# A change to a kernel

A Trainium2 kernel in Tile. Each change is traced through the code before it is run; then its result is given, and at the end why.

## The inputs

From the reference program:

~~~python
D_MODEL = 1024
BATCH = 1
SEQ = 1024
DEPTH = 1
D_ATTN = D_MODEL // 2
HEAD_DIM_A = 64
N_HEADS_A = D_ATTN // HEAD_DIM_A
DILATED_PAIRS = ((128, 1), (512, 4), (2048, 16))
D_REC = D_MODEL - D_ATTN
HGRN_EXPAND = 128
N_HEADS_R = D_REC // HGRN_EXPAND
HEAD_DIM_R = D_REC // N_HEADS_R
HGRN_CHUNK = 32
D_FORGET = N_HEADS_R * HGRN_EXPAND
D_IN = 3 * D_ATTN + 2 * D_FORGET + 2 * D_REC
N_EXPERTS = 32
TOP_K = 4
D_FF = D_MODEL
SWIGLU_LIMIT = 7.0
SWIGLU_ALPHA = 1.702
MOE_BLOCK = 128
EPS = 1e-6
kernel_name = "hymba_style_dilated_attn_hgrn2_moe_block"
_drawn_inputs = setup_inputs
def setup_inputs(seed: int = 0) -> dict:
    key = jax.random.key(seed)
    ks = jax.random.split(key, 20)
    def nrm(k, shape, scale):
        return jax.random.normal(k, shape, jnp.float32) * scale
    return {
        "x": nrm(ks[0], (BATCH, SEQ, D_MODEL), 1.0),
        "c": nrm(ks[1], (BATCH, D_MODEL), 1.0),
        "w_ada": nrm(ks[2], (DEPTH, D_MODEL, 6 * D_MODEL), 0.5 * D_MODEL ** -0.5),
        "b_ada": nrm(ks[3], (DEPTH, 6 * D_MODEL), 0.02),
        "g_pre_mix": 1.0 + nrm(ks[4], (DEPTH, D_MODEL), 0.05),
        "g_post_mix": 1.0 + nrm(ks[5], (DEPTH, D_MODEL), 0.05),
        "w_in": nrm(ks[6], (DEPTH, D_MODEL, D_IN), D_MODEL ** -0.5),
        "attn_norm_w": 1.0 + nrm(ks[7], (DEPTH, D_ATTN), 0.05),
        "hgrn_lb": nrm(ks[8], (DEPTH + 1, D_FORGET), 0.5),
        "hgrn_norm_w": 1.0 + nrm(ks[9], (DEPTH, D_REC), 0.05),
        "w_out": nrm(ks[10], (DEPTH, D_MODEL, D_MODEL), D_MODEL ** -0.5),
        "g_pre_ffn": 1.0 + nrm(ks[11], (DEPTH, D_MODEL), 0.05),
        "g_post_ffn": 1.0 + nrm(ks[12], (DEPTH, D_MODEL), 0.05),
        "w_router": nrm(ks[13], (DEPTH, D_MODEL, N_EXPERTS), D_MODEL ** -0.5),
        "b_router": nrm(ks[14], (DEPTH, N_EXPERTS), 0.01),
        "w_gu": nrm(ks[15], (DEPTH, N_EXPERTS, D_MODEL, 2 * D_FF), D_MODEL ** -0.5),
        "b_gu": nrm(ks[16], (DEPTH, N_EXPERTS, 2 * D_FF), 0.02),
        "w_down": nrm(ks[17], (DEPTH, N_EXPERTS, D_FF, D_MODEL), D_FF ** -0.5),
        "b_down": nrm(ks[18], (DEPTH, N_EXPERTS, D_MODEL), 0.02),
    }
def setup_inputs(seed=0):
    import zlib
    import numpy as np
    out = dict(_drawn_inputs(seed))
    spreads = {}
    factors = {'hgrn_lb': 2.836,
     'hgrn_norm_w': 2.939,
     'g_post_ffn': 4.264,
     'b_router': 2.699,
     'b_gu': 8.0,
     'b_down': 8.0}
    for name, (base, spread) in spreads.items():
        noise = np.random.default_rng([zlib.crc32(name.encode()), seed]).standard_normal(out[name].shape)
        drawn = base * np.exp(spread * noise) if base else spread * noise
        out[name] = __import__('jax').numpy.asarray(drawn.astype(out[name].dtype))
    for name, factor in factors.items():
        out[name] = (out[name] * factor).astype(out[name].dtype)
    return out
~~~

## The kernel

This version passes the check below. Parts that the changes do not touch are left out, as marked.

~~~python
from contextlib import ExitStack
from itertools import chain
import numpy as np
import concourse.bass as bass
import concourse.tile as tile
from concourse import mybir
from concourse.bass import ds
from concourse._compat import with_exitstack
F32 = mybir.dt.float32
F32R = mybir.dt.float32r
BF = mybir.dt.bfloat16
I32 = mybir.dt.int32
U32 = mybir.dt.uint32
AF = mybir.ActivationFunctionType
OP = mybir.AluOpType
AX = mybir.AxisListType
PSUM = bass.MemoryType.PSUM
DRAM = bass.MemoryType.DRAM
T, D, E, K, FF = 1024, 1024, 32, 4, 1024
NT, KT = T // 128, D // 128
HK = KT // 2
TRASH = 128
TROW = T + 128
CAPS = [352, 288, 256, 240, 224, 208, 200, 192, 180, 176, 164, 160, 152, 148, 144, 136] + [128] * 14 + [64] * 2
ROWS = 192
# ... lines 26 to 31 stand in the diff
    nc = tc.nc
    d = wk.tile([128, 128], F32, name="cdiff", tag="hf")
    nc.gpsimd.iota(d, pattern=[[1, 128]], base=0, channel_multiplier=-1,
                   allow_small_or_imprecise_dtypes=True)
    g.ident = cst.tile([128, 128], F32, name="ident")
    nc.vector.tensor_scalar(g.ident, d, 0.0, None, op0=OP.is_equal)
    g.fold = cm.tile([128, 32], F32, name="fold")
    nc.vector.tensor_add(g.fold, g.ident[:, 0:32], g.ident[:, 32:64])
    nc.vector.tensor_add(g.fold, g.fold, g.ident[:, 64:96])
    nc.vector.tensor_add(g.fold, g.fold, g.ident[:, 96:128])
    g.fold64 = cst.tile([128, 64], F32, name="fold64")
    nc.vector.tensor_add(g.fold64, g.ident[:, :64], g.ident[:, 64:])
    g.rows4 = cm.tile([4, 128], F32, name="rows4")
    nc.gpsimd.iota(g.rows4, pattern=[[1, 128]], base=0, channel_multiplier=-32,
                   allow_small_or_imprecise_dtypes=True)
    nc.vector.tensor_scalar(g.rows4, g.rows4, 0.0, None, op0=OP.is_equal)
    g.before = cm.tile([128, 128], BF, name="before")
    nc.vector.tensor_scalar(g.before, d, 0.0, None, op0=OP.is_gt)
    g.ones = cm.tile([128, 128], BF, name="ones")
    nc.vector.memset(g.ones, 1.0)
    g.iota32 = cst.tile([128, 32], F32, name="iota32")
    nc.gpsimd.iota(g.iota32, pattern=[[1, 32]], base=0, channel_multiplier=0,
                   allow_small_or_imprecise_dtypes=True)
    g.eoff = cm.tile([128, 32], F32, name="eoff")
    nc.gpsimd.iota(g.eoff, pattern=[[TROW, 32]], base=0, channel_multiplier=0,
                   allow_small_or_imprecise_dtypes=True)
    g.rev32 = cm.tile([128, 32], F32, name="rev32")
    nc.gpsimd.iota(g.rev32, pattern=[[-1, 32]], base=31, channel_multiplier=0,
                   allow_small_or_imprecise_dtypes=True)
    g.tok = cm.tile([128, NT], I32, name="tok")
    nc.gpsimd.iota(g.tok, pattern=[[128, NT]], base=0, channel_multiplier=1)
    g.ecol = cst.tile([64, 128], F32, name="ecol")
    g.ecol2 = cst.tile([64, 1], F32, name="ecol2")
    nc.gpsimd.iota(g.ecol2, pattern=[[0, 1]], base=0, channel_multiplier=1, allow_small_or_imprecise_dtypes=True)
    g.caps = cst.tile([64, E], F32, name="caps")
    k = 0
    while k < E:
        n = k
        while n < E and CAPS[n] == CAPS[k]:
            n += 1
        nc.gpsimd.memset(g.caps[:, k:n], float(CAPS[k]))
        k = n
    g.st8 = cst.tile([64, 8], F32, name="st8")
    nc.gpsimd.iota(g.st8, pattern=[[128, 8]], base=0, channel_multiplier=0, allow_small_or_imprecise_dtypes=True)
    for s in range(2):
        nc.gpsimd.iota(g.ecol[32 * s:32 * s + 32], pattern=[[0, 128]], base=0, channel_multiplier=1,
                       allow_small_or_imprecise_dtypes=True)
def moe_setup(g, tc, cst, wk, dram):
# ... lines 80 to 94 left out
    g.wr = cst.tile([128, KT, E], F32, name="wr")
# ... lines 96 to 104 left out
def moe_biases(g, tc, wp, wk):
    nc = tc.nc
    bg = wp.tile([64, 2 * FF], F32, name="bgraw", tag="raw")
# ... lines 108 to 111 left out
    nc.scalar.activation(g.bg, bg, AF.Copy)
    nc.vector.tensor_sub(g.bg[32:64], bg[32:64], g.bg[32:64].bitcast(F32))
def down_biases(g, tc, wk):
    nc = tc.nc
    raw = wk.tile([96, D], F32, name="bdraw", tag="pwl")
    for s in range(3):
        nc.scalar.dma_start(raw[32 * s:32 * s + 32], g.b_down[0])
    g.bd = wk.tile([96, D], F32R, name="bd", tag="wada")
    nc.vector.tensor_copy(g.bd, raw)
    nc.vector.tensor_sub(g.bd[64:96], raw[64:96], g.bd[64:96].bitcast(F32))
def router(g, tc, hT, sm, ps):
    nc = tc.nc
    p4 = ps.tile([128, 512], F32, name="pl4", tag="o")
    for kt in range(KT):
# ... lines 126 to 129 left out
    nc.scalar.activation(a4, p4[:, :128], AF.Copy)
# ... lines 131 to 133 left out
def router_consts(g, tc, cst, wk, sm, ps):
# ... lines 135 to 139 left out
    w = wk.tile([128, KT, 128], F32, name="shfw", tag="vt")
    nc.vector.tensor_copy(w, pt[:, :8, None].to_broadcast([128, KT, 128]))
# ... lines 142 to 184 left out
    for k in range(K):
        st = nc.gpsimd.indirect_dma_start(
            out=g.table[:, :], out_offset=bass.IndirectOffsetOnAxis(ap=di[:, k:k + 1], axis=0),
            in_=tk[:, k, :], in_offset=None)
        for o in g.scats:
            tc.declare_no_dep(st.ins, o, reason="each pair has its own row")
        g.scats.append(st.ins)
    nc.vector.tensor_copy(g.Msb, g.Msum)
    return oh, gate
def y_init(g, tc, t, oh, gate, sm, wk, ps):
    nc = tc.nc
    t2 = sm.tile([128, K, E], F32, name="tmp2")
    nc.vector.tensor_mul(t2, oh, gate[:, :, None].to_broadcast([128, K, E]))
    G = sm.tile([128, E], F32, name="G")
    nc.vector.tensor_reduce(G, t2.rearrange("p k e -> p e k"), AX.X, OP.add)
    g3 = sm.tile([128, 3, E], F32R, name="g3")
    nc.vector.tensor_copy(g3[:, 0], G)
    nc.vector.tensor_sub(g3[:, 1], G, g3[:, 0].bitcast(F32))
    nc.vector.tensor_copy(g3[:, 2], G)
    pt = ps.tile([128, 512], F32, name="pgt", tag="pa")
    nc.tensor.transpose(pt[:96, :128], g3.rearrange("p a e -> p (a e)").bitcast(F32), g.ident)
    gt = sm.tile([96, 128], F32R, name="gt")
    nc.vector.tensor_copy(gt, pt[:96, :128])
    yi = wk.tile([128, D], F32, name="yi", tag="vt")
    for hf in range(2):
        py = ps.tile([128, 512], F32, name="py", tag="pa")
        nc.tensor.matmul(py, gt, g.bd[:, hf * 512:(hf + 1) * 512], start=True, stop=True)
        nc.scalar.activation(yi[:, hf * 512:(hf + 1) * 512], py, AF.Copy)
    nc.scalar.dma_start(g.yacc[t * 128:(t + 1) * 128, :], yi)
def sort_experts(g, tc, cst, sm, ps):
    nc = tc.nc
    pc = ps.tile([128, 512], F32, name="pc", tag="o")
    nc.tensor.matmul(pc[:, :E], g.ones, g.Msb, start=True, stop=True)
    key = sm.tile([128, E], F32, name="key")
    nc.vector.scalar_tensor_tensor(key, pc[:, :E], 32.0, g.rev32, op0=OP.mult, op1=OP.add)
    g.ids = cst.tile([128, E], F32, name="ids")
    g.idi = cst.tile([128, E], U32, name="idi")
    g.srt = cst.tile([128, E], F32, name="srt")
    for r in range(4):
        s = slice(8 * r, 8 * r + 8)
        nc.vector.max(g.srt[:, s], key)
        nc.vector.max_index(g.idi[:, s], g.srt[:, s], key)
        if r < 3:
            k2 = sm.tile([128, E], F32, name=f"key{r}")
# ... lines 229 to 240 stand in the diff
        nc.tensor.matmul(out, xh[:, k0 + i, :], wh[:, i, :], start=start and i == 0, stop=False)
        nc.tensor.matmul(out, xl[:, k0 + i, :], wh[:, i, :], start=False, stop=False)
    for i in range(HK):
        nc.tensor.matmul(out, xh[:, k0 + i, :], wl[:, i, :], start=False, stop=stop and i == HK - 1)
def transpose_split(g, tc, src, th, tl, k0, n, ps):
    nc = tc.nc
    pt = ps.tile([128, 512], F32, name="pts", tag="tp")
    for a in range(n):
        nc.tensor.transpose(pt[:, a * 128:(a + 1) * 128], src[:, a * 128:(a + 1) * 128], g.ident)
    hv = th[:, k0:k0 + n, :].rearrange("p a b -> p (a b)")
    nc.scalar.activation(hv, pt[:, :n * 128], AF.Copy)
    nc.vector.tensor_sub(tl[:, k0:k0 + n, :].rearrange("p a b -> p (a b)"), pt[:, :n * 128], hv.bitcast(F32))
def load_gu(g, nc, raw, e, c, s):
    v = g.w_gu[0, ds(e, 1)].rearrange("o (k p) f -> (o p) k f", p=128)[:, s * HK:(s + 1) * HK]
    return [nc.sync.dma_start(raw[:, :, a * 256:(a + 1) * 256], v[:, :, a * FF + c * 256:a * FF + (c + 1) * 256])
            for a in range(2)]
def load_dn(g, nc, raw, e, c, s):
    v = g.w_down[0, ds(e, 1)].rearrange("o (k p) f -> (o p) k f", p=128)[:, s * HK:(s + 1) * HK]
    return [nc.sync.dma_start(raw, v[:, :, c * 512:(c + 1) * 512])]
def swiglu(nc, wk, p):
    n = p.shape[1] // 2
    gm = wk.tile([128, n], F32, name="gm", tag="gm")
    nc.vector.tensor_scalar_min(gm, p[:, :n], 7.0)
    lc = wk.tile([128, n], F32, name="lc", tag="lc")
    nc.vector.tensor_scalar(lc, p[:, n:], 7.0, -7.0, op0=OP.min, op1=OP.max)
    sg = wk.tile([128, n], F32, name="sg", tag="sga")
    nc.scalar.activation(sg, gm, AF.Sigmoid, scale=1.702)
    nc.vector.tensor_mul(gm, gm, sg)
    act = wk.tile([128, n], F32, name="act", tag="act")
    nc.vector.scalar_tensor_tensor(act, lc, 1.0, gm, op0=OP.add, op1=OP.mult)
    return act
class Expert:
    def __init__(self, g, tc, k, pools):
# ... lines 274 to 280 stand in the diff
            first = (self.g.scats[-1], self.g.gathered)[self.g.pieces]
# ... lines 282 to 288 stand in the diff
        if c == 0:
            self.y = [self.wk.tile([128, D], F32, name="y", tag="row") for _ in range(nb)]
        p = []
        for j in range(nb):
            if j % 2 == 0:
                pp = self.ps.tile([128, 2, 512], F32, name="pd", tag="mm")
            p.append(pp[:, j % 2])
        for s in range(2):
            wh, wl = self.piece(load_dn, c, s)
            for j, (o, r) in enumerate(self.blocks):
                for a, w in ((0, wh), (1, wh), (0, wl)):
                    for i in range(HK):
                        nc.tensor.matmul(p[j][:r], m(j, a, s * HK + i), w[:, i, :], start=s + a + i == 0 and w is wh,
                                         stop=s == 1 and w is wl and i == HK - 1)
            side()
        for j, (o, r) in enumerate(self.blocks):
            nc.scalar.activation(self.y[j][:r, c * 512:(c + 1) * 512], p[j][:r], AF.Copy,
                                 scale=self.tab[:r, j, 1:2].bitcast(F32))
        if c == 1:
            scatter_rows(self, self.y)
class Few(Expert):
    def prep(self):
        nc, g = self.tc.nc, self.g
        get_table(self)
        xg, = gather_rows(self)
        self.xh = self.wk.tile([128, KT, 128], F32R, name="xh", tag="xh")
        self.xl = self.wk.tile([128, KT, 128], F32R, name="xl", tag="xl")
        self.sel = self.sm.tile([64, 128], F32R, name="sel", bufs=2)
        nc.vector.tensor_scalar(self.sel, g.ecol, g.ids[:64, self.k:self.k + 1], None, op0=OP.is_equal)
        self.ah = self.wk.tile([128, KT, 128], F32R, name="ah", tag="ah")
        self.al = self.wk.tile([128, KT, 128], F32R, name="al", tag="al")
        for hf in range(2):
            yield
            transpose_split(g, self.tc, xg[:, hf * 512:(hf + 1) * 512], self.xh, self.xl, 4 * hf, 4, self.ps)
    def gu(self, c, side):
        nc, g = self.tc.nc, self.g
        p = self.ps.tile([128, 2, 512], F32, name="pg", tag="mm")[:, 0]
        for s in range(2):
            wh, wl = self.piece(load_gu, c, s)
            gemm3(nc, p, self.xh, self.xl, s * HK, wh, wl, s == 0, False)
            if s == 1:
                nc.tensor.matmul(p, self.sel, g.bg.rearrange("p (s f) -> p s f", s=2)[:, :, c * 256:(c + 1) * 256],
                                 start=False, stop=True)
            side()
        act = swiglu(nc, self.wk, p)
# ... lines 334 to 339 left out
class Half(Few):
    def prep(self):
# ... lines 342 to 344 left out
        self.x = self.wk.tile([128, KT, 2, 64], F32R, name="xs", tag="xh")
        self.sel = self.sm.tile([64, 128], F32R, name="sel", bufs=2)
        nc.vector.tensor_scalar(self.sel, g.ecol, g.ids[:64, self.k:self.k + 1], None, op0=OP.is_equal)
        self.a = self.wk.tile([128, KT, 2, 64], F32R, name="as", tag="ah")
        yield
        pt = self.ps.tile([128, 512], F32, name="pxs", tag="tp")
        for kt in range(KT):
            nc.tensor.transpose(pt[:, kt * 64:(kt + 1) * 64], xg[:64, kt * 128:(kt + 1) * 128], g.ident[:64, :64])
        self.parts(self.x, pt.rearrange("p (k n) -> p k n", k=KT))
    def parts(self, dst, src):
        nc = self.tc.nc
        nc.scalar.activation(dst[:, :, 0], src, AF.Copy)
        nc.vector.tensor_sub(dst[:, :, 1], src, dst[:, :, 0].bitcast(F32))
    def gemm(self, p, m, k0, wh, wl, start, stop):
        nc = self.tc.nc
        for i in range(HK):
            nc.tensor.matmul(p, m[:, k0 + i].rearrange("p a b -> p (a b)"), wh[:, i, :], start=start and i == 0,
                             stop=False, skip_group_check=True)
        for i in range(HK):
            nc.tensor.matmul(p[:64], m[:, k0 + i, 0], wl[:, i, :], start=False, stop=stop and i == HK - 1,
                             skip_group_check=True)
    def gu(self, c, side):
        nc, g = self.tc.nc, self.g
        p = self.ps.tile([128, 2, 512], F32, name="pgs", tag="mm")[:, 0]
        for s in range(2):
            wh, wl = self.piece(load_gu, c, s)
            self.gemm(p, self.x, s * HK, wh, wl, s == 0, False)
# ... lines 372 to 377 left out
        nc.scalar.activation(ev, p, AF.Copy)
# ... lines 379 to 387 left out
    def down(self, c, side):
# ... lines 389 to 392 left out
        for s in range(2):
            wh, wl = self.piece(load_dn, c, s)
            self.gemm(p, self.a, s * HK, wh, wl, s == 0, s == 1)
            side()
        nc.scalar.activation(self.y[0][:, c * 512:(c + 1) * 512], p, AF.Copy, scale=self.tab[:, 0, 1:2].bitcast(F32))
        if c == 1:
            for o in (0, 64):
                scatter(self, self.tab[:64, 0, 0:1], self.y[0][o:o + 64])
class Many(Expert):
    def prep(self):
        nc, g, n = self.tc.nc, self.g, self.n
        self.two = 2 * n <= 512
        get_table(self)
        self.x = self.wk.tile([128, KT, 2, n], F32R, name="xb", tag="xb")
        self.a = self.wk.tile([128, KT, 2, n], F32R, name="ab", tag="ab")
        rows = gather_rows(self)
        br = self.sm.tile([16, 128], F32, name="br", bufs=1)
        nc.gpsimd.dma_start(br, g.b_gu[0, ds(self.eg, 1)].rearrange("o (a f) -> (o a) f", f=128))
        for hf in range(2):
            for (o, r), xg in zip(self.blocks, rows):
                yield
                pt = self.ps.tile([128, 512], F32, name="pxb", tag="tp")
                for a in range(4):
                    k0 = (4 * hf + a) * 128
                    nc.tensor.transpose(pt[:, a * r:(a + 1) * r], xg[:r, k0:k0 + 128], g.ident[:r, :r])
                pv = pt[:, :4 * r].rearrange("p (a b) -> p a b", b=r)
                hv = self.x[:, 4 * hf:4 * hf + 4, 0, o:o + r]
                nc.scalar.activation(hv, pv, AF.Copy)
                nc.vector.tensor_sub(self.x[:, 4 * hf:4 * hf + 4, 1, o:o + r], pv, hv.bitcast(F32))
        yield
        pt = self.ps.tile([128, 512], F32, name="pbb", tag="tp")
        nc.tensor.transpose(pt[:, :16], br, g.ident[:16, :16])
        self.bias = self.sm.tile([128, 16], F32, name="bcol", bufs=2)
        nc.vector.tensor_copy(self.bias, pt[:, :16])
    def gemm(self, p, m, wh, wl, s, cols):
        nc, n = self.tc.nc, self.n
        hi, lo = [], []
        for i in range(HK):
            k = s * HK + i
            if self.two:
                hi.append((p[:, :2 * n], wh[:, i, cols], m[:, k].rearrange("p a b -> p (a b)")))
            else:
                hi.append((p[:, :n], wh[:, i, cols], m[:, k, 0]))
                hi.append((p[:, :n], wh[:, i, cols], m[:, k, 1]))
            lo.append((p[:, :n], wl[:, i, cols], m[:, k, 0]))
        seq = hi + lo if s == 0 else lo + hi
        for j, (o, w, x) in enumerate(seq):
            nc.tensor.matmul(o, w, x, start=s == 0 and j == 0, stop=s == 1 and j == len(seq) - 1,
                             skip_group_check=True)
    def gu(self, c, side):
# ... lines 443 to 449 stand in the diff
                    self.gemm(p[t][:, h], self.x, wh, wl, s, slice(c0, c0 + 128))
            side()
        gl = self.wk.tile([128, 2, 2, n], F32, name="gl", tag="gl")
        for t in range(2):
            for h in range(2):
                j = 8 * h + 2 * c + t
                src = p[t][:, h, n:2 * n] if self.two else p[t][:, h, :n]
                nc.scalar.activation(gl[:, t, h], src, AF.Identity, bias=self.bias[:, j:j + 1])
            if self.two:
                nc.vector.tensor_add(gl[:, t], gl[:, t], p[t][:, :, :n])
        sg = self.wk.tile([128, 2, n], F32, name="sgb", tag="sg")
        ft = slice(2 * c, 2 * c + 2)
        nc.vector.tensor_scalar_min(gl[:, :, 0], gl[:, :, 0], 7.0)
        nc.scalar.activation(sg, gl[:, :, 0], AF.Sigmoid, scale=1.702)
        nc.vector.tensor_scalar(gl[:, :, 1], gl[:, :, 1], 7.0, -7.0, op0=OP.min, op1=OP.max)
        nc.vector.tensor_mul(sg, sg, gl[:, :, 0])
        nc.vector.scalar_tensor_tensor(sg, gl[:, :, 1], 1.0, sg, op0=OP.add, op1=OP.mult)
        nc.scalar.activation(self.a[:, ft, 0], sg, AF.Copy)
        nc.vector.tensor_sub(self.a[:, ft, 1], sg, self.a[:, ft, 0].bitcast(F32))
    def down(self, c, side):
        nc, g, n = self.tc.nc, self.g, self.n
        if n >= ROWS and len(self.blocks) < 3:
            return self.down_rows(c, side, lambda j, a, kt: self.a[:, kt, a, 128 * j:128 * j + self.blocks[j][1]])
        if c == 0:
# ... lines 474 to 480 stand in the diff
        yt = self.wk.tile([128, 4, n], F32, name="yt", tag="gl")
        for t in range(2):
            ts = slice(2 * t, 2 * t + 2)
            if self.two:
                nc.scalar.activation(yt[:, ts], p[t][:, :, n:2 * n], AF.Copy)
                nc.vector.tensor_add(yt[:, ts], yt[:, ts], p[t][:, :, :n])
            else:
                nc.scalar.activation(yt[:, ts], p[t][:, :, :n], AF.Copy)
        def finish():
            for j, (o, r) in enumerate(self.blocks):
                yield
                pt = self.ps.tile([128, 512], F32, name="pyb", tag="tp")
                for t in range(4):
                    nc.tensor.transpose(pt[:r, t * 128:(t + 1) * 128], yt[:, t, o:o + r], g.ident)
                nc.scalar.activation(self.y[j][:r, c * 512:(c + 1) * 512], pt[:r, :], AF.Copy,
                                     scale=self.tab[:r, j, 1:2].bitcast(F32))
            if c == 1:
                scatter_rows(self, self.y)
        return finish()
def get_table(b):
    nc, g = b.tc.nc, b.g
    nb = (b.n + 127) // 128
    b.es = nc.sync.value_load(g.idi[0:1, b.k:b.k + 1], min_val=0, max_val=E - 1)
    b.eg = nc.gpsimd.value_load(g.idi[0:1, b.k:b.k + 1], min_val=0, max_val=E - 1)
    b.tab = g.cst.tile([128, 3, 2], I32, name="tab", bufs=3)
    q, e = (nc.gpsimd, b.eg) if g.gathered else (nc.sync, b.es)
    rows = g.table.rearrange("(e b p) w -> e p b w", e=E, p=128)[ds(e, 1), :, :nb, :]
    n = min(128, b.n)
    for o in range(0, 128, n):
        ld = q.dma_start(b.tab[o:o + n, :nb, :], rows[:, :n].rearrange("o p b w -> (o p) b w"))
        if g.gathered:
            b.tc.add_manual_dep(ld.ins, g.gathered.name, NOSYNC, reason="one expert's rows after the other's")
def gather_rows(b):
    nc, g = b.tc.nc, b.g
    out = []
    for j in range((b.n + 127) // 128):
        r = min(128, b.n - 128 * j)
        xg = b.wk.tile([128, D], F32, name="xg", tag="row")
        ga = nc.gpsimd.indirect_dma_start(
            out=xg[:r], out_offset=None, in_=g.hrows[:, :],
            in_offset=bass.IndirectOffsetOnAxis(ap=b.tab[:r, j, 0:1], axis=0))
        out.append(xg)
    g.gathered = ga.ins
    return out
def scatter(b, rows, y):
# ... lines 526 to 531 left out
class Side:
    def __init__(self):
        self.todo, self.now = [], 0
    def add(self, steps, wait=1):
        if steps is not None:
# ... lines 537 to 543 left out
    def step(self):
        if next(self.todo[0][0], self) is self:
            self.todo.pop(0)
    def until(self, steps):
        while any(x is steps for x, _ in self.todo):
            self.step()
def moe(g, tc, wp, wk, sm, ps):
    g.pieces, g.gathered = 0, None
    todo = [(Many if CAPS[k] > 128 else Few if CAPS[k] > 64 else Half)(g, tc, k, (wp, wk, sm, ps)) for k in ORDER]
# ... lines 553 to 558 left out
    moe_biases(g, tc, wp, wk)
# ... lines 560 to 592 left out
def rstd_sqrt(nc, sm, out, ssq, n, shape, name, bufs=None):
    kw = {} if bufs is None else {"bufs": bufs}
# ... lines 595 to 641 left out
def ada(g, tc, cst, wk, sm, ps, dram):
# ... lines 643 to 645 left out
    cs = wk.tile([8, 128], F32, name="cs", tag="oo")
    nc.scalar.activation(cs, cr, AF.Sigmoid)
    nc.vector.tensor_mul(cs, cs, cr)
    pt = ps.tile([128, 512], F32, name="pct", tag="tp")
    nc.tensor.transpose(pt[:, :8], cs, g.ident[:8, :8])
# ... lines 651 to 655 left out
def ada_group(g, tc, q, wk, sm, ps):
    nc = tc.nc
    for s in range(2):
        c0 = q * 2048 + s * 1024
        acc = wk.tile([128, 1024], F32, name="acc", tag="acc")
        for kt in range(KT):
# ... lines 662 to 677 left out
        for j in range(2):
            r = slice(32 * j, 32 * j + 1)
# ... lines 680 to 682 left out
def ada_third(g, tc, w, wk, ps):
# ... lines 684 to 689 left out
    for kt in range(KT):
        for j in range(4):
            nc.tensor.matmul(pa[32 * j:32 * j + 1, :], g.cT[:, kt:kt + 1],
                             w[kt // 4][:, kt % 4, j * 512:(j + 1) * 512], start=False, stop=kt == KT - 1,
                             skip_group_check=True)
    nc.scalar.activation(modr[:, :256], pa[:, :256], AF.Copy)
# ... lines 696 to 717 left out
def turn_x(g, tc, xs, wk, sm, ps, early, evac):
# ... lines 719 to 728 left out
    if early:
        for a, x in enumerate(xs):
            nc.scalar.activation(x, x, AF.Copy, scale=r[:, a:a + 1])
# ... lines 732 to 736 left out
    for kt in range(KT):
# ... lines 738 to 745 left out
def make_h(g, tc, cst, big, wk, sm, ps, between):
# ... lines 747 to 749 left out
    for kt in range(KT):
        nc.sync.dma_start(w[kt // 4][:, kt % 4, :], g.w_ada[0, kt * 128:(kt + 1) * 128, 0:2048])
    def keep(kt, pt):
        if kt % 2:
            nc.scalar.activation(g.y[kt][:, :512], pt, AF.Copy)
# ... lines 755 to 762 left out
    g.hh = big.tile([128, KT, T], F32R, name="hh", tag="bh")
    g.hl = big.tile([128, KT, T], F32R, name="hl", tag="bl")
    def finish(kt, src, hf):
        hs = slice(hf * 512, (hf + 1) * 512)
        full = g.y[kt][:, hs]
        if hf == 0 and kt % 2:
            nc.gpsimd.tensor_scalar(full, src, g.scm[:, kt:kt + 1], g.shm[:, kt:kt + 1], op0=OP.mult, op1=OP.add)
        else:
            nc.scalar.activation(full, src, AF.Identity, bias=g.shm[:, kt:kt + 1], scale=g.scm[:, kt:kt + 1])
        if kt % 4 == 3 or (hf == 0 and kt % 4):
            nc.scalar.activation(g.hh[:, kt, hs], full, AF.Copy)
        else:
            nc.vector.tensor_copy(g.hh[:, kt, hs], full)
        nc.vector.tensor_sub(g.hl[:, kt, hs], full, g.hh[:, kt, hs].bitcast(F32))
    late = turn_x(g, tc, x1, wk, sm, ps, False, lambda kt, pt: finish(kt, pt, 1))
    for kt in range(KT):
        finish(kt, g.y[kt][:, :512], 0)
        if kt == 7:
            next(late)
    for _ in late:
        pass
def vec_cols(g, tc, cst, wk, sm, ps):
    nc = tc.nc
    rows = wk.tile([24, 128], F32, name="vrows", tag="oo")
    nc.sync.dma_start(rows[0:8], g.g_pre_mix.rearrange("o (k p) -> (o k) p", p=128))
    nc.sync.dma_start(rows[8:12], g.attn_norm_w.rearrange("o (k p) -> (o k) p", p=128))
    nc.sync.dma_start(rows[12:16], g.hgrn_norm_w.rearrange("o (k p) -> (o k) p", p=128))
    nc.sync.dma_start(rows[16:24], g.hgrn_lb.rearrange("o (k p) -> (o k) p", p=128))
    pt = ps.tile([128, 512], F32, name="pvt", tag="tp")
    nc.tensor.transpose(pt[:, :24], rows, g.ident[:24, :24])
    v = cst.tile([128, 24], F32, name="vcols")
    nc.vector.tensor_copy(v, pt[:, :24])
    g.gpre, g.anw, g.hnw = v[:, 0:8], v[:, 8:12], v[:, 12:16]
    m = sm.tile([128, 4], F32, name="lbm")
    nc.vector.tensor_max(m, v[:, 16:20], v[:, 20:24])
    e = sm.tile([128, 2, 4], F32, name="lbe")
    for s in range(2):
        nc.vector.tensor_sub(e[:, s], v[:, 16 + 4 * s:20 + 4 * s], m)
    nc.scalar.activation(e, e, AF.Exp)
    nc.vector.tensor_add(m, e[:, 0], e[:, 1])
    nc.vector.reciprocal(m, m)
    g.lb = cst.tile([128, 4], F32, name="lb")
    g.lb1 = cst.tile([128, 4], F32, name="lb1")
    nc.vector.tensor_mul(g.lb, e[:, 0], m)
    nc.vector.tensor_scalar(g.lb1, g.lb, -1.0, 1.0, op0=OP.mult, op1=OP.add)
def proj_weights(g, tc, fb, wk):
    nc = tc.nc
    raw = wk.tile([128, KT, 128], F32, name="wraw", tag="wraw")
# ... lines 811 to 818 stand in the diff
    early, g.first = g.first, None
    wh, wl = early or proj_weights(g, tc, fb, wk)
    for hf in range(2):
        p = ps.tile([128, 512], F32, name="pp", tag="mm")
        hs = slice(hf * 512, (hf + 1) * 512)
        parts = ((wh, g.hh), (wh, g.hl), (wl, g.hh))
        order = [(a, b, kt) for a, b in parts for kt in range(KT)]
        if early:
            order.sort(key=lambda x: x[2])
        for n, (a, b, kt) in enumerate(order):
            nc.tensor.matmul(p, a[:, kt, :], b[:, kt, hs], start=n == 0, stop=n == 3 * KT - 1)
        evac(p, hf)
def tok_major(g, tc, src, dst, ps, eng):
    nc = tc.nc
    for hf in range(2):
        pt = ps.tile([128, 512], F32, name="ptm", tag="tp")
        for a in range(4):
            i = 4 * hf + a
            nc.tensor.transpose(pt[:, a * 128:(a + 1) * 128], src[:, i * 128:(i + 1) * 128], g.ident)
        d = dst[:, 4 * hf:4 * hf + 4, :].rearrange("p a b -> p (a b)")
        if eng == "act":
            nc.scalar.activation(d, pt, AF.Copy)
        else:
            nc.vector.tensor_copy(d, pt)
def hgrn_consts(g, tc, cst, wk):
    nc = tc.nc
    d = wk.tile([128, 128], F32, name="hdist", tag="vt")
    nc.gpsimd.iota(d, pattern=[[1, 128]], base=0, channel_multiplier=-1, allow_small_or_imprecise_dtypes=True)
    nc.vector.tensor_scalar(d, d, 0.0, None, op0=OP.is_ge)
    g.hmask = cst.tile([128, 128], mybir.dt.uint8, name="hmask")
    nc.vector.tensor_copy(g.hmask, d)
    g.at = []
    for i in range(2):
        z = cst.tile([128, 128], F32, name=f"at{i}")
        nc.vector.memset(z, 0.0)
        g.at.append(z)
def hgrn_unit(g, tc, r, wk, sm, ps):
    nc = tc.nc
    f = wk.tile([128, T], F32, name="hf_f", tag="pj")
    def ev_f(p, hf):
        hs = slice(hf * 512, (hf + 1) * 512)
        s = nc.scalar.activation(f[:, hs], p, AF.Sigmoid)
        tc.add_manual_dep(s.ins, g.xroot.name, NOSYNC, reason="table set")
    proj(g, tc, 16 + r, wk, ps, ev_f)
    nc.vector.tensor_scalar(f, f, g.lb1[:, r:r + 1], g.lb[:, r:r + 1], op0=OP.mult, op1=OP.add)
# ... lines 864 to 877 left out
    nc.scalar.activation(kk[:, :, 0], f4[:, :, 0], AF.Copy)
    nc.vector.tensor_mul(kk[:, :, 1:2], f4[:, :, 0:1], decay(1, 1))
    nc.scalar.activation(kk[:, :, 2], f4[:, :, 1], AF.Copy)
    nc.vector.tensor_mul(kk[:, :, 3:5], kk[:, :, 1:3], decay(2, 2))
    nc.scalar.activation(kk[:, :, 5], f4[:, :, 2], AF.Copy)
# ... lines 883 to 892 left out
    def ev_q(p, hf):
        hs = slice(hf * 512, (hf + 1) * 512)
# ... lines 895 to 902 left out
    def ev_v(p, hf):
        nc.scalar.activation(vT[:, hf * 512:(hf + 1) * 512], p, AF.Copy)
# ... lines 905 to 908 left out
    def ev_g(p, hf):
        hs = slice(hf * 512, (hf + 1) * 512)
# ... lines 911 to 916 left out
    for i in range(NT):
        isl = slice(i * 128, (i + 1) * 128)
        pa = ps.tile([128, 512], F32, name="pat", tag="tp")
        nc.tensor.matmul(pa[:, :128], ke[:, isl], q[:, isl], start=True, stop=True, skip_group_check=True)
        for c in range(1, 4):
            cs = slice(32 * c, 32 * c + 32)
            nc.tensor.matmul(pa[:32 * c, cs], kk[:, i, c * (c - 1) // 2:c * (c + 1) // 2],
# ... lines 924 to 945 left out
    for hf in range(2):
# ... lines 947 to 949 left out
        hs = slice(hf * 512, (hf + 1) * 512)
# ... lines 951 to 953 left out
def attn_unit(g, tc, u, wk, sm, ps):
    nc = tc.nc
    tl, last = [], []
    for w in range(3):
        x = wk.tile([128, T], F32, name=f"a_{w}", tag="pj")
        def ev(p, hf, x=x, w=w):
# ... lines 960 to 962 left out
            last.append(nc.scalar.activation(d, p, AF.Copy).ins)
# ... lines 964 to 973 left out
    for ch, m in ((0, 128), (1, 64)):
# ... lines 975 to 978 left out
        nc.scalar.activation(far[:m, ch].rearrange("p r d -> p (r d)"), pt[:m], AF.Copy)
    y = g.y[u]
    for gr in range(4):
# ... lines 982 to 984 left out
        for hh in range(2):
            hs = slice(64 * hh, 64 * hh + 64)
# ... lines 987 to 991 left out
            for qi in range(2):
# ... lines 993 to 1001 left out
                if fw:
                    for r in range(4):
                        rr = slice(32 * r, 32 * r + 32)
# ... lines 1005 to 1020 left out
                nc.scalar.activation(pt_sb[:, s0:qi + 2, qi, :],
                                     pt[:, :nw].rearrange("p (a b) -> p a b", b=128), AF.Copy)
# ... lines 1023 to 1034 left out
        for s, qa, qb in near:
            for hh in range(2):
                hs = slice(64 * hh, 64 * hh + 64)
                nc.tensor.matmul(po[hs, qa * 128:qb * 128], v[:, j0 + s, hs], pts[hh][:, s, qa:qb, :],
                                 start=s == 1, stop=gr == 0 and s == 2, skip_group_check=True)
        for ch, m in fars:
            for r in range(4):
                for hh in range(2):
                    hs = slice(64 * hh, 64 * hh + 64)
# ... lines 1044 to 1064 left out
        py = ps.tile([128, 512], F32, name="psY", tag="pa")
# ... lines 1066 to 1084 left out
def wout_split(g, tc, big, wk):
    nc = tc.nc
    g.oh = big.tile([128, KT, D], F32R, name="woh", tag="bh")
    g.ol = big.tile([128, KT, D], F32R, name="wol", tag="bl")
    for kt in range(KT):
        raw = wk.tile([128, D], F32, name="oraw", tag="wraw")
        nc.sync.dma_start(raw, g.w_out[0, kt * 128:(kt + 1) * 128, :])
        nc.scalar.activation(g.oh[:, kt, :], raw, AF.Copy)
        nc.gpsimd.tensor_sub(g.ol[:, kt, :], raw, g.oh[:, kt, :].bitcast(F32))
def mix_out_tile(g, tc, t, wk, sm, ps):
    nc = tc.nc
    tsl = slice(t * 128, (t + 1) * 128)
    ysp = wk.tile([128, 2, KT, 128], F32R, name="ysp", tag="pt", bufs=2)
    for kt in range(KT):
        nc.scalar.activation(ysp[:, 0, kt, :], g.y[kt][:, tsl], AF.Copy)
# ... lines 1100 to 1104 left out
    halves = [slice(hf * 512, (hf + 1) * 512) for hf in range(2)]
    for hf, cs in enumerate(halves):
        p = ps.tile([128, 512], F32, name="pwo", tag=("mm", "s")[t % 2])
        n = 0
        for a, b in ((0, g.oh), (1, g.oh), (0, g.ol)):
            for kt in range(KT):
                nc.tensor.matmul(p, ysp[:, a, kt, :], b[:, kt, cs], start=n == 0, stop=n == 3 * KT - 1)
# ... lines 1112 to 1114 left out
        nc.vector.tensor_mul(y[:, cs], p, g.gm[:, cs])
# ... lines 1116 to 1122 left out
    hT = wk.tile([128, KT, 128], F32, name="rhT", tag="pj")
    for hf, cs in enumerate(halves):
        nc.vector.scalar_tensor_tensor(x[:, cs], y[:, cs], r, x[:, cs], op0=OP.mult, op1=OP.add)
        nc.vector.tensor_mul(u[:, cs], x[:, cs], g.scf[:, cs])
        jk = wk.tile([128, 512], F32, name="o_jk", tag="hf")
        nc.scalar.activation(jk, x[:, cs], AF.Square, accum_out=sq2[:, hf:hf + 1])
# ... lines 1129 to 1132 left out
        nc.scalar.activation(hT[:, 4 * hf:4 * hf + 4, :].rearrange("p a b -> p (a b)"), pt, AF.Copy)
# ... lines 1134 to 1156 left out
def final(g, tc, wp, wk, sm):
    nc = tc.nc
    for t in range(0, NT, 2):
        ys = []
        sq = sm.tile([128, 2], F32, name="f_sq", bufs=2)
        for a in range(2):
            y = wp.tile([128, D], F32, name="fy", tag=("raw", "wh", "raw", "wl")[(t + a) % 4])
# ... lines 1164 to 1221 left out
def overflow(g, tc, wp, wk, sm, ps):
    nc = tc.nc
    n = nc.values_load(g.nov[0:1, 0:1], min_val=0, max_val=64)
    with tc.For_i(0, n, 1) as i:
# ... lines 1226 to 1238 left out
        xt = wk.tile([128, KT, 128], F32, name="xt", tag="xh")
        for hf in range(2):
            turn(xg[:, hf * 512:(hf + 1) * 512], xt, 4 * hf, 4)
        bias = wp.tile([1, 2 * FF], F32, name="bias1", tag="raw")
# ... lines 1243 to 1245 left out
        at = wk.tile([128, KT, 128], F32, name="avt", tag="ah")
        y = wk.tile([128, D], F32, name="yv", tag="row")
        for c in range(4):
# ... lines 1249 to 1251 left out
            for s in range(2):
                raw = wp.tile([128, HK, 512], F32, name="raw", tag="raw")
                load_gu(g, nc, raw, es, c, s)
                for k in range(HK):
                    nc.tensor.matmul(p, xt[:, s * HK + k, :], raw[:, k, :], start=False,
# ... lines 1257 to 1259 left out
        for c in range(2):
            p = ps.tile([128, 512], F32, name="pdv", tag="mm")
            for s in range(2):
                raw = wp.tile([128, HK, 512], F32, name="raw", tag="raw")
                load_dn(g, nc, raw, es, c, s)
                for k in range(HK):
                    nc.tensor.matmul(p, at[:, s * HK + k, :], raw[:, k, :], start=s == 0 and k == 0,
                                     stop=s == 1 and k == HK - 1)
            nc.scalar.activation(y[:, c * 512:(c + 1) * 512], p, AF.Copy, scale=tab[:, 0, 1:2].bitcast(F32))
# ... lines 1269 to 1271 left out
class Pool:
    def __init__(self, pool, bufs):
        self.pool, self.bufs = pool, bufs
    def tile(self, shape, dtype, name=None, tag=None, bufs=None):
        bufs = bufs or self.bufs.get(tag)
        kw = {} if bufs is None else {"bufs": bufs}
        return self.pool.tile(shape, dtype, name=name, tag=tag, **kw)
@with_exitstack
def layer(ctx: ExitStack, tc: tile.TileContext, args):
    g = Ctx()
    for n, a in args.items():
        setattr(g, n, a)
    cst = ctx.enter_context(tc.tile_pool(name="cst", bufs=1))
    g.cst = cst
    dram = ctx.enter_context(tc.tile_pool(name="dram", bufs=1, space=DRAM))
    with ExitStack() as mx:
        ps = Pool(mx.enter_context(tc.tile_pool(name="ps", bufs=1, space=PSUM)),
                  {"mm": 2, "s": 2, "tp": 2, "o": 1, "pa": 1})
        big = mx.enter_context(tc.tile_pool(name="big", bufs=1))
        yp = mx.enter_context(tc.tile_pool(name="yp", bufs=1))
        wk = Pool(mx.enter_context(tc.tile_pool(name="wk", bufs=1)),
                  {"pj": 5, "w": 3, "vt": 1, "pt": 2, "wraw": 2, "wada": 1, "acc": 1, "oo": 2, "kk": 1, "pwh": 2, "pwl": 2, "hf": 1})
        cm = mx.enter_context(tc.tile_pool(name="cm", bufs=1))
        sm = mx.enter_context(tc.tile_pool(name="sm", bufs=1))
        consts(g, tc, cst, cm, wk)
        ada(g, tc, cm, wk, sm, ps, dram)
        vec_cols(g, tc, cm, wk, sm, ps)
        g.y = [yp.tile([128, T], F32, name=f"y{k}") for k in range(KT)]
        def masks():
            hgrn_consts(g, tc, cm, wk)
            attn_bias(g, tc, cm, wk)
        make_h(g, tc, cm, big, wk, sm, ps, masks)
        g.side = chain(*(ada_group(g, tc, q, wk, sm, ps) for q in (1, 2)))
        for r in range(NHR):
            hgrn_unit(g, tc, r, wk, sm, ps)
            if r == 0:
                moe_setup(g, tc, cm, wk, dram)
        for u in range(NHA):
            attn_unit(g, tc, u, wk, sm, ps)
        for _ in g.side:
            pass
        wout_split(g, tc, big, wk)
        bcast_rows(g, tc, wk)
        down_biases(g, tc, wk)
        router_consts(g, tc, cm, wk, sm, ps)
        rows = [mix_out_tile(g, tc, t, wk, sm, ps) for t in range(NT)]
        for t in range(NT + 1):
            if t:
                next(rows[t - 1])
            if t < NT:
                next(rows[t])
            if t:
                next(rows[t - 1])
            if t == NT:
                sort_experts(g, tc, cst, sm, ps)
            if t > 1:
# ... lines 1328 to 1334 stand in the diff
    sm = ctx.enter_context(tc.tile_pool(name="sm2", bufs=1))
    moe(g, tc, wp, wk, sm, ps)
    overflow(g, tc, wp, wk, sm, ps)
    final_load(g, tc, wk, sm)
    final(g, tc, wp, wk, sm)
_INS = ["x", "c", "w_ada", "b_ada", "g_pre_mix", "g_post_mix", "w_in", "attn_norm_w", "hgrn_lb", "hgrn_norm_w",
        "w_out", "g_pre_ffn", "g_post_ffn", "w_router", "b_router", "w_gu", "b_gu", "w_down", "b_down"]
def kernel(**inputs):
    import concourse.bacc as bacc
    from concourse.bass_utils import run_bass_kernel_spmd
    nc = bacc.Bacc("TRN2", target_bir_lowering=False, num_devices=1)
    arrays, args = {}, {}
    for name in _INS:
        a = np.ascontiguousarray(inputs[name])
        arrays[f"in_{name}_dram"] = a
        args[name] = nc.dram_tensor(f"in_{name}_dram", a.shape, mybir.dt.from_np(a.dtype),
                                    kind="ExternalInput").ap()
    args["out"] = nc.dram_tensor("out_0_dram", (1, T, D), F32, kind="ExternalOutput").ap()
    with tile.TileContext(nc) as tc:
        layer(tc, args)
    r = run_bass_kernel_spmd(nc, [arrays], core_ids=[0])
    return r.results[0]["out_0_dram"]
~~~

## The check

Each version is built for the chip and then run in the instruction-level simulator with its race detector on. The run must end, and the outputs must be finite and agree with the reference within bounds. A version can fail by a data race, a semaphore race, a deadlock, NaN or inf, wrong values, a read of memory that it has not written, or a refusal by the build. The simulator fills memory that was never written with NaN and refuses most reads of bytes that still belong to an earlier tile. Tile gives a tile its slot at its first write; tiles of one tag take their slots in the order in which the code first writes them, while other ready work may be reordered; a deadlock over slots is found when the kernel is built. The race detector takes semaphore waits and drains, with what follows from them, as order. Queue order serves between TensorE's matmuls and transposes, except in the row-tile case below; on another engine it does not order a compute instruction's write after an earlier compute instruction's read, whatever the distance. It also counts as data races, when nothing orders them, two engines on one PSUM bank and 32-partition quadrant, reads included; two matmuls from different row tiles of one tiling mode into one bank and quadrant; and two Pool instructions in which different Q7 cores both read or both write the same 16 partitions, the cores being counted from each operand's start partition. A wait on an engine's compute instruction covers its earlier compute instructions. Most reads of SBUF or PSUM bytes last written under another tensor's name are refused, padding included.

## Change 1, to the kernel above

~~~diff
--- before.py
+++ after.py
@@ -26,6 +26,7 @@
 ORDER = [1, 30, 0, 31] + [k for i in range(2, 16) for k in (i, 14 + i)]
 SYNC = mybir.DependencyInfo(mybir.DependencyClass.Sync, mybir.DependencyReason.DATA)
 NOSYNC = mybir.DependencyInfo(mybir.DependencyClass.NoSync, mybir.DependencyReason.DATA)
+TILES, BLOCKS, PAIRS = (0, 1, 2, 3), [0, 1, 2, 3], [0, 2, 1, 3]
 class Ctx:
     pass
 def consts(g, tc, cst, cm, wk):
@@ -229,12 +230,18 @@
             nc.vector.match_replace(k2, g.srt[:, s], key, -1.0)
             key = k2
     nc.vector.tensor_copy(g.ids, g.idi)
-def split(g, tc, raw, wp):
+def split(g, tc, raw, wp, by):
     nc = tc.nc
     wh = wp.tile([128, HK, 512], F32R, name="wh", tag="wh")
     wl = wp.tile([128, HK, 512], F32R, name="wl", tag="wl")
-    nc.scalar.activation(wh, raw, AF.Copy)
-    nc.vector.tensor_sub(wl, raw, wh.bitcast(F32))
+    for i in by:
+        if by is TILES:
+            h, lo, r = wh[:, i], wl[:, i], raw[:, i]
+        else:
+            cs = slice(i * 128, (i + 1) * 128)
+            h, lo, r = wh[:, :, cs], wl[:, :, cs], raw[:, :, cs]
+        nc.scalar.activation(h, r, AF.Copy)
+        nc.vector.tensor_sub(lo, r, h.bitcast(F32))
     return wh, wl
 def gemm3(nc, out, xh, xl, k0, wh, wl, start, stop):
     for i in range(HK):
@@ -274,7 +281,7 @@
         self.g, self.tc, self.k, self.n = g, tc, k, CAPS[k]
         self.wp, self.wk, self.sm, self.ps = pools
         self.blocks = [(o, min(128, self.n - o)) for o in range(0, self.n, 128)]
-    def piece(self, load, c, s):
+    def piece(self, load, c, s, by=TILES):
         raw = self.wp.tile([128, HK, 512], F32, name="raw", tag="raw")
         loads = load(self.g, self.tc.nc, raw, self.es, c, s)
         if self.g.pieces < 2:
@@ -282,7 +289,7 @@
             for x in loads:
                 self.tc.add_manual_dep(x.ins, first.name, SYNC, reason="the first rows come first")
         self.g.pieces += 1
-        return split(self.g, self.tc, raw, self.wp)
+        return split(self.g, self.tc, raw, self.wp, by)
     def down_rows(self, c, side, m):
         nc = self.tc.nc
         nb = len(self.blocks)
@@ -443,7 +450,7 @@
         nc, g, n = self.tc.nc, self.g, self.n
         p = [self.ps.tile([128, 2, 512], F32, name="pgb", tag="mm") for _ in range(2)]
         for s in range(2):
-            wh, wl = self.piece(load_gu, c, s)
+            wh, wl = self.piece(load_gu, c, s, PAIRS)
             for t in range(2):
                 for h in range(2):
                     c0 = h * 256 + t * 128
@@ -474,7 +481,7 @@
             self.y = [self.wk.tile([128, D], F32, name="y", tag="row") for _ in self.blocks]
         p = [self.ps.tile([128, 2, 512], F32, name="pdb", tag="mm") for _ in range(2)]
         for s in range(2):
-            wh, wl = self.piece(load_dn, c, s)
+            wh, wl = self.piece(load_dn, c, s, BLOCKS)
             for t in range(4):
                 self.gemm(p[t // 2][:, t % 2], self.a, wh, wl, s, slice(t * 128, (t + 1) * 128))
             side()
@@ -811,8 +818,10 @@
     nc.sync.dma_start(raw, g.w_in[0].rearrange("(k p) f -> p k f", p=128)[:, :, fb * 128:(fb + 1) * 128])
     wh = wk.tile([128, KT, 128], F32R, name="pwh", tag="pwh")
     wl = wk.tile([128, KT, 128], F32R, name="pwl", tag="pwl")
-    nc.scalar.activation(wh, raw, AF.Copy)
-    nc.vector.tensor_sub(wl, raw, wh.bitcast(F32))
+    n = 2 if 12 <= fb else KT
+    for i in range(0, KT, n):
+        nc.scalar.activation(wh[:, i:i + n], raw[:, i:i + n], AF.Copy)
+        nc.vector.tensor_sub(wl[:, i:i + n], raw[:, i:i + n], wh[:, i:i + n].bitcast(F32))
     return wh, wl
 def proj(g, tc, fb, wk, ps, evac):
     nc = tc.nc
@@ -1328,7 +1337,7 @@
                 next(rows[t - 2], None)
         next(rows[-1], None)
     ps = Pool(ctx.enter_context(tc.tile_pool(name="ps2", bufs=1, space=PSUM)), {"mm": 3, "tp": 2})
-    wp = Pool(ctx.enter_context(tc.tile_pool(name="wp", bufs=1)), {"raw": 4, "wh": 3, "wl": 3})
+    wp = Pool(ctx.enter_context(tc.tile_pool(name="wp", bufs=1)), {"raw": 4, "wh": 4, "wl": 3})
     wk = Pool(ctx.enter_context(tc.tile_pool(name="wk2", bufs=1)),
               {"row": 6, "xh": 1, "xl": 1, "ah": 1, "al": 1, "xb": 1, "ab": 1, "gl": 2, "sg": 1,
                "gm": 1, "sga": 1, "lc": 1, "act": 1})
~~~

### Trace

1. The diff in order.
 - Hunk 1 adds the module names `TILES` (a tuple), `BLOCKS` and `PAIRS` (lists).
 - Hunk 2 gives `split` a fifth parameter `by` and replaces one ACT copy and one DVE subtract per piece by four of each, over tags `raw`, `wh`, `wl`.
 - Hunks 3 and 4 give `piece` a default `by=TILES` and pass it on.
 - Hunk 5 has `Many.gu` pass `PAIRS`.
 - Hunk 6 has `Many.down` pass `BLOCKS`.
 - Hunk 7 cuts `proj_weights` into four steps of two k-tiles when `12 <= fb`; tags `wraw`, `pwh`, `pwl`.
 - Hunk 8 raises tag `wh` from 3 to 4 slots.

2. Names and dispatch. `if by is TILES:` compares identity. The default argument is evaluated when the class body runs, after the module-level line, and binds the same tuple object. `BLOCKS` and `PAIRS` are other objects, so they take the `else` arm. `BLOCKS` has the same values as `TILES`, but it is a list, so the test is not confused. The one printed caller of `split` is `piece`, which now supplies `by`. `overflow` loads `raw` and multiplies it directly, with no `split`.

3. Does the `TILES` arm cover everything? `wh` is `[128, 4, 512]`. Trips i = 0, 1, 2, 3 write `wh[:, i]`, each `[128, 512]`, 2048 bytes at offsets 0, 2048, 4096 and 6144. The union is the 8192 bytes. `wl` follows with the same ranges, and `raw[:, i]` has the same shape. The raw tile is full beforehand: `load_gu` writes columns 0:256 and 256:512 for all four k, and `load_dn` writes the whole tile.

4. Does the `else` arm cover everything? With `BLOCKS`, i = 0 gives columns 0:128, i = 1 gives 128:256, i = 2 gives 256:384, i = 3 gives 384:512, each for all four k. With `PAIRS` the trips are 0, 2, 1, 3, again each once. The column union is 0:512, so no NaN bytes remain for a matmul to read.

5. Does the `PAIRS` order fit the reader? `Many.gu` forms `c0 = h * 256 + t * 128`: (t0,h0) is 0, (t0,h1) is 256, (t1,h0) is 128, (t1,h1) is 384. These are blocks 0, 2, 1, 3. Even if the orders differed, each matmul's read of `wh[:, i, cols]` would depend on the write that overlaps it, so only time would be lost. `Many.down` walks t = 0..3, matching `BLOCKS`.

6. Is each sliced operand legal? `wh[:, :, cs]` has dim 0 as 128 partitions, then step 512 count 4, then step 1 count 128. The later steps stay inside the 2048-element row, so the Trainium skill's SBUF rule that partitions come from dim 0 alone is met. The ACT copy writes F32R in SBUF from F32; the DVE subtract takes `r` and `h.bitcast(F32)`, both SBUF from partition 0, so its two inputs start in one quadrant and the page's two-input hang does not apply. No PSUM or GpSimd operand appears.

7. Values. `h = Copy(r)` rounded to F32R and `lo = r - h` are elementwise, so cutting the domain alters nothing. Within a trip the subtract reads `h` that the preceding ACT instruction wrote: cross-engine, the same bytes, a read-after-write that Tile turns into a wait. The next trip's ACT write touches other bytes of `wh`, so it and the running subtract do not conflict. In the `else` arm the ranges interleave per k (for k = 0, bytes 0:512 against 512:1024), still disjoint; if the tracker judges by bounding range it adds a wait, never removes one.

8. Slot reuse. Each piece takes one slot of `raw`, `wh`, `wl`. For piece 0 the `wh` slot is 0; piece 3 uses slot 3; piece 4 waits for piece 0's release, which depends on all its accessors: four ACT writes, four DVE reads, and every matmul. `wl` still has three, so piece 3's first subtract waits for the matmuls of piece 0. Is an overwrite possible while a late DVE read or matmul of the old tile runs? The release covers every accessor, not merely the last written line, which closes the write-after-read question.

9. Can unequal depths deadlock? Piece 3's wl[0] waits on piece 0's matmuls. Those need piece 0's wh and wl, both written by earlier instructions, and a `mm` PSUM slot whose earlier holder is evacuated from earlier pieces. Nothing in that chain needs piece 3. ACT may run a piece-3 copy early, but the later ACT evacuation of pieces 0 and 1 does not depend on the blocked subtract. Now that a piece has four copies, does the second copy need the first subtract? No: it writes fresh bytes in the slot already held. Run in program order, one piece is live at a time, so within every tag the allocation order can be satisfied.

10. Manual dependencies. `piece` attaches `SYNC` edges only to the load instructions for the first two pieces, and `split` follows unchanged in position. No edge names an ACT or DVE instruction of `split`, so none dangles.

11. `proj_weights`. For `fb = 16`, n = 2 and i = 0, 2, 4, 6: slices 0:2, 2:4, 4:6, 6:8 of `KT` = 8, all covered. For fb below 12, n = 8 and the single trip i = 0 is the old pair. `proj` reads `a[:, kt, :]` for kt 0..7 after these writes; the early sort by kt only follows availability. Both forms return the same tiles.

12. `final` shares the tags: `("raw", "wh", "raw", "wl")[(t + a) % 4]`, a tile of 4096 bytes inside the 8192-byte slots. An extra `wh` slot changes which address it lands on. The tile fills are in lines left out; its own written bytes are what it would read, whichever slot it lands on.

13. Space. The new slot adds 4 × 512 × 4 = 8192 bytes per partition.
 - wp: raw 32768, wh 32768, wl 24576, together 90112.
 - wk2: row 24576; xh, xl, ah, al 16384; xb and ab at n = 352, 22528 each, 45056; gl 2 × 5632 = 11264; sg 2816; gm, sga, lc, act 4096. Together 104192.
 - Printed cst tiles: about 2080. Printed sm2 tiles: sel 1024, br 512, bcol 128, f_sq 64 (two slots padded to 32), so 1728.
 The printed sum is 198112. `g.bg` is left out; its slicing implies 2048 columns, 8192 bytes, giving 206304 if it stands alone. The Trainium skill gives about 208 KiB usable, 212992. That leaves roughly 6500 bytes for tiles in left-out lines (among them those of `Half`, `overflow`, `final_load`), whose tags are not visible. The total cannot be closed; the printed part fits.

14. Neighbours. The added ACT copies all use `AF.Copy`, which the skill calls filler in every table set, so no different function set is forced. The added instructions touch SBUF only, so no new bank conflict arises.

15. Weighing. No line yields wrong coverage, an unordered access or a slot cycle. The riskiest new access is the matmul read of `wh[:, i, cols]` from a tile `wh` assembled from four partial writes; it is closed by `for i in by` visiting each of the four indices once, with Tile's dependencies on the overlapping writes. The remaining doubt is the unseen share of the SBUF budget, which would show as a build refusal. The forecast is a pass.

Verdict before the run: it passes the check (chance of passing: 86 in 100).

### Result

The version passed the check.

## Why change 1 passed

A near version read memory that it had not written, or went out of bounds:

~~~text
RuntimeError: Attempt to read data for sbuf tensor wh_6900 (id: 1043) accessed memory that's potentially conflicting with
  - wol_5005 (line 1092, id: 664)
~~~

From that version to this one (the hunks that bear on the fault; 7 others are left out):

~~~diff
--- before.py
+++ after.py
@@ -230,14 +231,16 @@
             key = k2
     nc.vector.tensor_copy(g.ids, g.idi)
-def split(g, tc, raw, wp):
+def split(g, tc, raw, wp, by):
     nc = tc.nc
     wh = wp.tile([128, HK, 512], F32R, name="wh", tag="wh")
     wl = wp.tile([128, HK, 512], F32R, name="wl", tag="wl")
-    nc.scalar.activation(wh[:, 0:1], raw[:, 0:1], AF.Copy)
-    nc.vector.tensor_sub(wl[:, 0:2], raw[:, 0:2], wh[:, 0:2].bitcast(F32))
-    nc.scalar.activation(wh[:, 1:2], raw[:, 1:2], AF.Copy)
-    nc.scalar.activation(wh[:, 2:3], raw[:, 2:3], AF.Copy)
-    nc.vector.tensor_sub(wl[:, 2:4], raw[:, 2:4], wh[:, 2:4].bitcast(F32))
-    nc.scalar.activation(wh[:, 3:4], raw[:, 3:4], AF.Copy)
+    for i in by:
+        if by is TILES:
+            h, lo, r = wh[:, i], wl[:, i], raw[:, i]
+        else:
+            cs = slice(i * 128, (i + 1) * 128)
+            h, lo, r = wh[:, :, cs], wl[:, :, cs], raw[:, :, cs]
+        nc.scalar.activation(h, r, AF.Copy)
+        nc.vector.tensor_sub(lo, r, h.bitcast(F32))
     return wh, wl
 def gemm3(nc, out, xh, xl, k0, wh, wl, start, stop):
~~~

The easiest place to break is the order inside `split`: each subtract needs its slice of `wh` already written by the copy. The passing code has, in each trip, `nc.scalar.activation(h, r, AF.Copy)` and then `nc.vector.tensor_sub(lo, r, h.bitcast(F32))` on the identical `h`, so the read has a prior write to wait on. The four indices cover all of `wh` and `wl`.

The near version shows the loss. It writes `wh[:, 0:1]`, then subtracts over `wh[:, 0:2]`; the copy to `wh[:, 1:2]` comes afterwards. Tile records dependencies in code order, so that copy can only be a later write, never a source. The tile `wh` takes its slot at its first write, over bytes that `wol`, from the closed `big` pool, had held. The message names exactly `wh` read against `wol`. The likely read is `wh[:, 1]`; the second subtract, over `wh[:, 2:4]`, has the same flaw with `wh[:, 3]`.

The deciding rule is the checker's: most reads of bytes last written under another tensor's name are refused. The message shows it. What a chip does with the near version is not run; by the code it would subtract stale bytes.

The trace in hindsight. Step 7 decided it: the subtract "reads `h` that the preceding ACT instruction wrote". Steps 3 and 4 add that the trips cover every column and k-tile, and step 11 does the same for `proj_weights`. 

Step 15 words the closing risk as index coverage plus dependencies; copy before subtract, the point on which the near version failed, stands only in step 7.

Step 13 rested on left-out lines: its printed sum recounts to 198112, and 206304 with the inferred `g.bg`. The pass settles that the extra `wh` slot fits, and that the unequal depths of `wh` and `wl` in step 9 do not deadlock. Step 12 left the fills in `final` unseen; the pass settles that for the simulator only.

To carry over. When a whole-tile copy and subtract are cut into slices, check for each subtract that every slice it reads was written by an earlier line, since a copy placed after it in the code gives it nothing to wait on.
